# A change to a kernel

A Trainium2 kernel in Tile for eight cores. Each change is traced through the code before it is run; then its result is given, and at the end why.

## The inputs

From the reference program:

~~~python
D_MODEL = 2048
BATCH = 1
SEQ = 256
DEPTH = 1
ATTN_WIDTH = D_MODEL // 2
ATTN_HEAD_DIM = 128
N_ATTN_HEADS = ATTN_WIDTH // ATTN_HEAD_DIM
SSM_WIDTH = D_MODEL - ATTN_WIDTH
SSM_HEAD_DIM = 64
N_SSM_HEADS = SSM_WIDTH // SSM_HEAD_DIM
N_SSM_GROUPS = 2
SSM_HEADS_PER_GROUP = N_SSM_HEADS // N_SSM_GROUPS
D_STATE = 128
SSM_CONV = 4
SSM_CHUNK = 256
SSM_CONV_CH = SSM_WIDTH + 2 * N_SSM_GROUPS * D_STATE
MOBA_BLOCK = 256
MOBA_TOPK = 3
MOBA_Q_CHUNK = 32
REL_BUCKETS = 32
REL_MAX_DIST = 128
FFN_DIM = 5632
FFN_CONV = 3
IN_COLS = 3 * ATTN_WIDTH + 2 * SSM_WIDTH + 2 * N_SSM_GROUPS * D_STATE + N_SSM_HEADS
EPS = 1e-6
kernel_name = 'hymba_moba_ssd_convffn_adaln'
_drawn_inputs = setup_float32
def setup_float32(seed: int = 0) -> dict:
    key = jax.random.key(0)
    ks = jax.random.split(key, 24)
    f32 = jnp.float32
    nrm = lambda k, shape, sc: jax.random.normal(k, shape, f32) * sc
    dt0 = jnp.exp(jax.random.uniform(ks[10], (DEPTH, N_SSM_HEADS), f32)
                  * (math.log(0.1) - math.log(0.001)) + math.log(0.001))
    return {
        'x': nrm(ks[0], (BATCH, SEQ, D_MODEL), 1.0),
        'c': nrm(ks[1], (BATCH, D_MODEL), 1.0),
        'w_ada': nrm(ks[2], (DEPTH, D_MODEL, 6 * D_MODEL), 0.5 * D_MODEL ** -0.5),
        'b_ada': nrm(ks[3], (DEPTH, 6 * D_MODEL), 0.01),
        'norm_mix_g': 1.0 + nrm(ks[4], (DEPTH, D_MODEL), 0.05),
        'w_in': nrm(ks[5], (DEPTH, D_MODEL, IN_COLS), D_MODEL ** -0.5),
        'rel_bias': nrm(ks[6], (REL_BUCKETS, N_ATTN_HEADS), 0.2),
        'attn_norm_g': 1.0 + nrm(ks[7], (DEPTH, ATTN_WIDTH), 0.05),
        'conv_ssm_w': nrm(ks[8], (DEPTH, SSM_CONV, SSM_CONV_CH), SSM_CONV ** -0.5),
        'conv_ssm_b': nrm(ks[9], (DEPTH, SSM_CONV_CH), 0.01),
        'dt_bias': dt0 + jnp.log(-jnp.expm1(-dt0)),
        'a_log': jnp.log(jax.random.uniform(ks[11], (DEPTH, N_SSM_HEADS), f32, 1.0, 16.0)),
        'd_skip': 1.0 + nrm(ks[12], (DEPTH, N_SSM_HEADS), 0.1),
        'ssm_norm_g': 1.0 + nrm(ks[13], (DEPTH, SSM_WIDTH), 0.05),
        'w_out': nrm(ks[14], (DEPTH, ATTN_WIDTH + SSM_WIDTH, D_MODEL), (ATTN_WIDTH + SSM_WIDTH) ** -0.5),
        'norm_ffn_g': 1.0 + nrm(ks[15], (DEPTH, D_MODEL), 0.05),
        'w_up': nrm(ks[16], (DEPTH, D_MODEL, 2 * FFN_DIM), D_MODEL ** -0.5),
        'conv_ffn_w': nrm(ks[17], (DEPTH, FFN_CONV, 2 * FFN_DIM), FFN_CONV ** -0.5),
        'conv_ffn_b': nrm(ks[18], (DEPTH, 2 * FFN_DIM), 0.01),
        'w_down': nrm(ks[19], (DEPTH, FFN_DIM, D_MODEL), FFN_DIM ** -0.5),
        'final_norm_g': 1.0 + nrm(ks[20], (D_MODEL,), 0.05),
    }
def setup_float32(seed=0):
    import zlib
    import numpy as np
    out = dict(_drawn_inputs(seed))
    spreads = {}
    factors = {'b_ada': 3.818,
     'norm_mix_g': 3.261,
     'rel_bias': 2.914,
     'attn_norm_g': 5.412,
     'conv_ssm_b': 21.467,
     'd_skip': 111.785,
     'ssm_norm_g': 4.974,
     'norm_ffn_g': 3.674,
     'conv_ffn_b': 8.0}
    for name, (base, spread) in spreads.items():
        noise = np.random.default_rng([zlib.crc32(name.encode()), seed]).standard_normal(out[name].shape)
        drawn = base * np.exp(spread * noise) if base else spread * noise
        out[name] = __import__('jax').numpy.asarray(drawn.astype(out[name].dtype))
    for name, factor in factors.items():
        out[name] = (out[name] * factor).astype(out[name].dtype)
    return out
def setup_inputs():
    return {k: jnp.asarray(v).astype(jnp.bfloat16) for k, v in setup_float32(0).items()}
~~~

## The kernel

This version passes the check below.

~~~python
import math
import ml_dtypes
import numpy as np
import concourse.bass as bass
from concourse import mybir
BF = mybir.dt.bfloat16
F32 = mybir.dt.float32
AF = mybir.ActivationFunctionType
OP = mybir.AluOpType
AX = mybir.AxisListType
ET = mybir.EngineType
NEG = -1.0e30
EPS = 1e-6
D = 2048
S = 256
KT = 16
FF = 5632
FS = 704
GROUPS = [list(range(8))]
def input_shard_spec():
    c8 = ("core_a", "core_b", "hbm")
    c4 = ("core_b", "hbm")
    return {
        "norm_mix_g": (None, c8),
        "rel_bias": (None, c4),
        "attn_norm_g": (None, c4),
        "ssm_norm_g": (None, c4),
        "dt_bias": (None, c4),
        "a_log": (None, c4),
        "d_skip": (None, c4),
        "w_out": (None, None, c8),
        "norm_ffn_g": (None, c8),
        "w_down": (None, None, c8),
        "final_norm_g": (c8,),
    }
def _const_tables():
    i = np.arange(128)
    ident = np.eye(128, dtype=np.float32)
    flip = np.ascontiguousarray(ident[::-1])
    ones = np.ones((128, 128), np.float32)
    upper = (i[:, None] <= i[None, :]).astype(np.float32)
    big = np.concatenate([ident, flip, upper, ones, upper], axis=1)
    hot = np.zeros((33, 384), np.float32)
    m = np.arange(383)
    dist = 255 - m
    n = np.maximum(dist, 0)
    nf = np.maximum(n, 16).astype(np.float32)
    large = 16 + (np.log(nf / np.float32(16)) / np.float32(math.log(128 / 16)) * np.float32(16)).astype(np.int32)
    large = np.minimum(large, 31)
    bucket = np.where(n < 16, n, large)
    for j in range(383):
        if dist[j] >= 0:
            hot[bucket[j], j] = 1.0
        else:
            hot[32, j] = NEG
    selm = np.zeros((8, 4 * 128), np.float32)
    selm[0:4, 0:128] = 1.0 / 1024
    selm[4:6, 128:256] = 1.0 / 512
    selm[6:8, 256:384] = 1.0 / 512
    selm[:, 384:512] = 1.0 / 2048
    b = ml_dtypes.bfloat16
    return big.astype(b), hot.astype(b), selm.astype(b)
def kernel(tc, ins, outs):
    nc = tc.nc
    big_np, hot_np, sel_np = _const_tables()
    big_d = nc.inline_tensor(big_np, name="k_big")
    hot_d = nc.inline_tensor(hot_np, name="k_hot")
    sel_d = nc.inline_tensor(sel_np, name="k_sel")
    u_d = nc.dram_tensor("u_scratch", [2, 384], BF)
    x, c = ins["x"], ins["c"]
    w_ada, w_in, w_up = ins["w_ada"], ins["w_in"], ins["w_up"]
    w_out, w_down = ins["w_out"], ins["w_down"]
    pid = nc.partition_id()
    sync_dep = mybir.DependencyInfo(mybir.DependencyClass.Sync, mybir.DependencyReason.DATA)
    with (
        tc.sbuf_pool(name="sb", bufs=1) as sb,
        tc.psum_pool(name="ps", bufs=6) as psp,
        tc.psum_pool(name="acc", bufs=1) as accp,
    ):
        cnt = [0]
        def T(shape, dt=BF, name=None, tag=None, **kw):
            cnt[0] += 1
            nm = name or f"t{cnt[0]}"
            return sb.tile(shape, dt, name=nm, tag=tag or nm, **kw)
        def PS(dt=F32, name=None):
            cnt[0] += 1
            return psp.tile([128, 512 if dt == F32 else 1024], dt, name=name or f"p{cnt[0]}", tag="bank")
        dn = [accp.tile([128, 512], F32, name=f"dn{i}") for i in range(2)]
        def busy(n):
            for _ in range(n):
                nc.tensor.matmul(dn[1][:, 0:512], ident, big[:, 0:512], start=True, stop=True)
        def spin(n):
            for _ in range(n):
                nc.tensor.matmul(dn[1][:, 0:1], ident, big[:, 0:1], start=True, stop=True)
        weights = []
        def wload(out, in_, eng=None, depth=4):
            i = (eng or nc.sync).dma_start(out=out, in_=in_)
            if depth and len(weights) >= depth:
                tc.add_manual_dep(i.ins, weights[-depth].ins.name, sync_dep, reason="pace")
            weights.append(i)
            return i
        c_sb = T([16, 128], name="c_sb")
        nc.scalar.dma_start(out=c_sb[:], in_=c[0, :].rearrange("(k p) -> k p", p=128))
        big = T([128, 640], name="big")
        nc.scalar.dma_start(out=big[:], in_=big_d[:, :])
        ident = big[:, 0:128]
        flip = big[:, 128:256]
        upper = big[:, 256:384]
        ones = big[:, 384:512]
        tri_full = big[:, 256:512]
        gmask = big[:, 256:640]
        ada_src = w_ada[0].rearrange("(k p) (n c) -> p k n c", p=128, c=D)
        ada = {}
        def load_ada(kind, depth, parts=range(4), after=None):
            if kind not in ada:
                ada[kind] = T([128, KT, 256], name=f"ada{kind}", tag="ada" if kind != 5 else "H", bufs=3 if kind != 5 else 2)
            t = ada[kind]
            for h in parts:
                i = wload(t[:, 4 * h : 4 * h + 4, :], ada_src[:, 4 * h : 4 * h + 4, kind, bass.ds(pid * 256, 256)], depth=depth)
                if after is not None and h == parts[0]:
                    tc.add_manual_dep(i.ins, after.ins.name, sync_dep, reason="leave the DMA queues to the exchange")
        x_sb = T([128, 2, D], name="x_sb", tag="x0")
        for i in range(2):
            nc.sync.dma_start(out=x_sb[:, i, :], in_=x[0, 128 * i : 128 * i + 128, :])
        load_ada(1, 0)
        rows1 = T([16, 128], name="rows1")
        nc.sync.dma_start(
            out=rows1[0:12, :],
            in_=ins["b_ada"][0].rearrange("(n c) -> n c", c=D)[:, bass.ds(pid * 256, 256)].rearrange("n (i p) -> n i p", p=128),
        )
        nc.sync.dma_start(out=rows1[12:14, :], in_=ins["norm_mix_g"][0].rearrange("(i p) -> i p", p=128))
        nc.sync.dma_start(out=rows1[14:16, :], in_=ins["norm_ffn_g"][0].rearrange("(i p) -> i p", p=128))
        load_ada(0, 0)
        a = pid // 4
        arm_index = {e: 1 - a for e in (ET.PE, ET.Activation, ET.DVE)}
        j4 = pid % 4
        g2 = j4 // 2
        w_in_t = w_in[0].rearrange("(k p) c -> p k c", p=128)
        win = T([128, KT, 768], name="win", tag="A")
        wdt = T([128, KT, 4], name="wdt")
        off = [
            pid * 256 + a * 2048,
            pid * 256 + a * 2048 + 1024,
            nc.s_assert_within((1 - a) * (j4 * 256) + a * (g2 * 128 + 3072) + 2048, 2048, 5248, skip_runtime_bounds_check_because="pid is in range(8)"),
            nc.s_assert_within((1 - a) * (j4 * 256) + a * (g2 * 128 + 3200) + 2176, 2176, 5504, skip_runtime_bounds_check_because="pid is in range(8)"),
        ]
        wid = [256, 256, 128, 128]
        pos = [0, 256, 512, 640]
        def load_win(s_, after=None, parts=range(4)):
            kk = KT // 4
            for h in parts:
                i = wload(
                    win[:, kk * h : kk * h + kk, pos[s_] : pos[s_] + wid[s_]],
                    w_in_t[:, kk * h : kk * h + kk, bass.ds(off[s_], wid[s_])],
                )
                if after is not None and h == parts[0]:
                    tc.add_manual_dep(i.ins, after.ins.name, sync_dep, reason="leave the DMA queues to the exchange")
        load_win(0, parts=range(2))
        hot = T([33, 384], name="hot")
        rel = T([33, 2], name="rel")
        nc.gpsimd.memset(rel[:], 1.0)
        nc.gpsimd.dma_start(out=hot[:], in_=hot_d[:, :])
        nc.gpsimd.dma_start(out=rel[0:32, :], in_=ins["rel_bias"][:, :])
        rows2 = T([24, 128], name="rows2")
        cw = ins["conv_ssm_w"][0]
        cb = ins["conv_ssm_b"]
        nc.gpsimd.dma_start(out=rows2[0:8, :], in_=cw[:, bass.ds(j4 * 256, 256)].rearrange("t (i p) -> t i p", p=128))
        nc.gpsimd.dma_start(out=rows2[8:12, :], in_=cw[:, bass.ds(g2 * 128 + 1024, 128)])
        nc.gpsimd.dma_start(out=rows2[12:16, :], in_=cw[:, bass.ds(g2 * 128 + 1280, 128)])
        nc.gpsimd.dma_start(out=rows2[16:18, :], in_=cb[0:1, bass.ds(j4 * 256, 256)].rearrange("o (i p) -> (o i) p", p=128))
        nc.gpsimd.dma_start(out=rows2[18:19, :], in_=cb[0:1, bass.ds(g2 * 128 + 1024, 128)])
        nc.gpsimd.dma_start(out=rows2[19:20, :], in_=cb[0:1, bass.ds(g2 * 128 + 1280, 128)])
        nc.gpsimd.dma_start(out=rows2[20:22, :], in_=ins["attn_norm_g"][0].rearrange("(i p) -> i p", p=128))
        nc.gpsimd.dma_start(out=rows2[22:24, :], in_=ins["ssm_norm_g"][0].rearrange("(i p) -> i p", p=128))
        xo = T([128, 2, 256], name="xo")
        nc.gpsimd.dma_start(out=xo[:], in_=x[0].rearrange("(i p) d -> p i d", p=128)[:, :, bass.ds(pid * 256, 256)])
        hv = T([128, 3, 4], name="hv")
        for i, nm in enumerate(("dt_bias", "a_log", "d_skip")):
            nc.gpsimd.dma_start(out=hv[:, i, :], in_=bass.AP(ins[nm], 0, [[0, 128], [1, 4]]))
        nc.gpsimd.dma_start(out=wdt[:], in_=w_in_t[:, :, bass.ds(j4 * 4 + 5632, 4)])
        def columns(rows, n, name, dt=F32):
            p = PS(BF)
            nc.tensor.transpose(p[:, 0:n], rows[0:n, :], ident[0:n, 0:n])
            t = T([128, n], dt, name=name)
            nc.vector.tensor_copy(t[:], p[:, 0:n])
            return t
        def mod_dots(kind):
            p = PS()
            for i in range(2):
                for k in range(KT):
                    nc.tensor.matmul(p[:, i : i + 1], ada[kind][:, k, 128 * i : 128 * i + 128], sc[:, k : k + 1], start=(k == 0), stop=(k == KT - 1))
            return p
        def mod_vec(kind):
            p = mod_dots(kind)
            t = T([128, 2], F32, name=f"mod{kind}")
            nc.vector.tensor_tensor(t[:], p[:, 0:2], v1[:, 2 * kind : 2 * kind + 2], op=OP.add)
            return t
        def gather(dst, src, pattern):
            with tc.collective(replica_groups=GROUPS, shared_outs=[dst], sems=1) as cc:
                (recv,) = cc.sems
                inc = cc.remote_dma_broadcast_einops(dst, src, remote_sem=recv, repeat=pattern)
                cc.wait_inc(recv, inc, acquire=[dst])
        mark_t = T([128, 1], F32, name="mark_t")
        def gathers(*triples, marked=None, waits=()):
            mark = None
            with tc.collective(replica_groups=GROUPS, shared_outs=[t[0] for t in triples], sems=len(triples)) as cc:
                incs = []
                waited = 0
                for n, (d, s_, p_) in enumerate(triples):
                    incs.append(cc.remote_dma_broadcast_einops(d, s_, remote_sem=cc.sems[n], repeat=p_, sizes={"q": 4} if "q" in p_ else None))
                    if n == marked:
                        mark = tc.keep_in_program_order(nc.gpsimd.memset(mark_t[:], 0.0))
                    ready = len(triples) if n == len(triples) - 1 else waits[n] if waits else 0
                    for m in range(waited, ready):
                        cc.wait_inc(cc.sems[m], incs[m], acquire=[triples[m][0]])
                    waited = max(waited, ready)
            return mark
        sc = T([128, 16], name="sc")
        ce = T([128, 16], F32, name="ce")
        gs = T([128, 2, 2], F32, name="gs")
        gsa = T([128, 8, 2, 2], F32, name="gsa")
        junk = T([128, D], name="junk", tag="wo")
        ss = T([128, 2], F32, name="ss")
        rs = T([128, 2], F32, name="rs")
        eps_t = T([128, 1], F32, name="eps_t")
        xT = T([128, KT, S], name="xT", tag="H", bufs=2)
        hT = T([128, KT, S], name="hT", tag="H", bufs=2)
        scr = T([128, 8 * 2 * 258], name="scr", tag="E2")
        dg = scr[:, 0:2048].rearrange("p (i c) -> p i c", i=16)
        u_sb = T([2, 384], name="u_sb")
        bias_r = T([128, 2, 256], name="bias_r")
        xoT = T([128, 2, S], name="xoT")
        pad = T([128, 4, 4 + S], name="pad")
        identf = T([128, 128], F32, name="identf")
        with tc.manual_schedule(engines={ET.PE, ET.Activation, ET.DVE, ET.Pool}):
            nc.vector.memset(eps_t[:], EPS)
            nc.gpsimd.memset(pad[:], 0.0)
            nc.gpsimd.tensor_copy(identf[:], ident)
            nc.scalar.preload_act_table_set("natural_log_exp_and_others")
            pc = PS(BF)
            nc.tensor.transpose(pc[:, 0:16], c_sb[:], ident[0:16, 0:16])
            nc.scalar.activation(ce[:], pc[:, 0:16], AF.Exp, scale=-1.0)
            nc.vector.tensor_scalar(ce[:], ce[:], 1.0, None, op0=OP.add)
            nc.vector.reciprocal(ce[:], ce[:])
            nc.vector.tensor_tensor(sc[:], ce[:], pc[:, 0:16], op=OP.mult)
            spin(48)
            busy(12)
            for i in range(2):
                nc.scalar.activation(junk[:], x_sb[:, i, :], AF.Square, accum_out=ss[:, i : i + 1])
                nc.scalar.activation(rs[:, i : i + 1], ss[:, i : i + 1], AF.Ln, bias=eps_t[:], scale=1.0 / D)
                nc.scalar.activation(rs[:, i : i + 1], rs[:, i : i + 1], AF.Exp, scale=-0.5)
                nc.vector.tensor_scalar(x_sb[:, i, :], x_sb[:, i, :], rs[:, i : i + 1], None, op0=OP.mult)
            v1 = columns(rows1, 16, "v1")
            m1 = mod_vec(1)
            nc.vector.scalar_tensor_tensor(gs[:, 0, :], m1[:], 1.0, v1[:, 12:14], op0=OP.add, op1=OP.mult)
            def turn_x(q):
                p = PS(BF)
                for kk in range(4):
                    for i in range(2):
                        k = 4 * q + kk
                        nc.tensor.transpose(p[:, 256 * kk + 128 * i : 256 * kk + 128 * i + 128], x_sb[:, i, 128 * k : 128 * k + 128], ident)
                dst = xT[:, 4 * q : 4 * q + 4, :].rearrange("p k t -> p (k t)")
                if q % 2:
                    nc.vector.tensor_copy(dst, p[:])
                else:
                    nc.scalar.copy(dst, p[:])
            def shift_dots(k0, k1):
                for k in range(k0, k1):
                    for i in range(2):
                        nc.tensor.matmul(p0[i][:, 0:1], ada[0][:, k, 128 * i : 128 * i + 128], sc[:, k : k + 1], start=(k == 0), stop=(k == KT - 1))
            turn_x(0)
            turn_x(1)
            p0 = [PS() for i in range(2)]
            turn_x(2)
            shift_dots(0, 8)
            turn_x(3)
            shift_dots(8, KT)
            for i in range(2):
                gs_done = nc.vector.tensor_tensor(gs[:, 1, i : i + 1], p0[i][:, 0:1], v1[:, i : i + 1], op=OP.add)
            load_win(0, gs_done, parts=(2, 3))
            load_win(2)
            load_win(3)
            load_win(1)
            v2 = columns(rows2, 24, "v2")
            pu = PS()
            nc.tensor.matmul(pu[0:2, 0:384], rel[:], hot[:], start=True, stop=True)
            nc.vector.tensor_copy(u_sb[:], pu[0:2, 0:384])
            gather(gsa[:], gs[:], "R p a b -> S p R a b")
            nc.gpsimd.dma_start(out=u_d[:, :], in_=u_sb[:])
            pxo = PS(BF)
            for dt_ in range(2):
                for i in range(2):
                    nc.tensor.transpose(pxo[:, 256 * dt_ + 128 * i : 256 * dt_ + 128 * i + 128], xo[:, i, 128 * dt_ : 128 * dt_ + 128], ident)
            nc.vector.tensor_copy(xoT[:].rearrange("p a t -> p (a t)"), pxo[:, 0:512])
            busy(5)
            for k in range(KT):
                s1 = gsa[:, k // 2, 0, k % 2 : k % 2 + 1]
                s2 = gsa[:, k // 2, 1, k % 2 : k % 2 + 1]
                if k % 3 == 2:
                    nc.scalar.activation(hT[:, k, :], xT[:, k, :], AF.Identity, bias=s2, scale=s1)
                else:
                    nc.vector.tensor_scalar(hT[:, k, :], xT[:, k, :], s1, s2, op0=OP.mult, op1=OP.add)
            for i in range(8):
                nc.gpsimd.tensor_scalar(dg[:, i, :], ident, v2[:, i : i + 1], None, op0=OP.mult)
            nc.gpsimd.dma_start(out=bias_r[:], in_=bass.AP(u_d, 0, [[1, 128], [384, 2], [1, 256]]))
            for i in range(8, 16):
                nc.gpsimd.tensor_scalar(dg[:, i, :], ident, v2[:, i : i + 1], None, op0=OP.mult)
            sel = T([8, 512], name="sel")
            nc.gpsimd.dma_start(out=sel[:], in_=sel_d[:, :])
            rows3 = T([44, 128], name="rows3")
            fw = ins["conv_ffn_w"][0].rearrange("t (g c) -> t g c", c=FF)
            fb = ins["conv_ffn_b"].rearrange("t (g c) -> t g c", c=FF)
            for g in range(2):
                nc.gpsimd.dma_start(out=rows3[15 * g : 15 * g + 15, :], in_=fw[:, g, bass.ds(pid * FS, 640)].rearrange("t (i p) -> t i p", p=128))
                nc.gpsimd.dma_start(out=rows3[33 + 5 * g : 38 + 5 * g, :], in_=fb[0, g : g + 1, bass.ds(pid * FS, 640)].rearrange("o (i p) -> (o i) p", p=128))
            nc.gpsimd.dma_start(out=rows3[30:33, :].rearrange("t (g c) -> t g c", g=2), in_=fw[:, :, bass.ds(pid * FS + 640, 64)])
            nc.gpsimd.dma_start(out=rows3[43:44, :].rearrange("t (g c) -> t g c", g=2), in_=fb[:, :, bass.ds(pid * FS + 640, 64)])
            fin_g = T([128, 256], name="fin_g")
            nc.gpsimd.dma_start(out=fin_g[:], in_=bass.AP(ins["final_norm_g"], 0, [[0, 128], [1, 256]]))
        load_ada(2, 4)
        load_ada(4, 4)
        load_ada(3, 4)
        wo = T([128, KT, 256], name="wo", tag="wo")
        def load_out(h, after=None):
            i = wload(wo[:, 4 * h : 4 * h + 4, :], w_out[0].rearrange("(k p) c -> p k c", p=128)[:, 4 * h : 4 * h + 4, :])
            if after is not None:
                tc.add_manual_dep(i.ins, after.ins.name, sync_dep, reason="leave the DMA queues to the exchange")
        load_out(0)
        load_out(1)
        load_out(2)
        load_out(3)
        load_ada(5, 4, range(2))
        wu = T([128, KT, 2, FS], name="wu")
        wu_src = w_up[0].rearrange("(k p) (g c) -> p k g c", p=128, c=FF)
        def load_up(c0, c1, after=None, first=0, parts=range(8)):
            for g in range(2):
                for kq in range(4):
                    if 4 * g + kq not in parts:
                        continue
                    i = wload(wu[:, 4 * kq : 4 * kq + 4, g, c0:c1], wu_src[:, 4 * kq : 4 * kq + 4, g, bass.ds(pid * FS + c0, c1 - c0)])
                    if after is not None and 4 * g + kq == first:
                        tc.add_manual_dep(i.ins, after.ins.name, sync_dep, reason="leave the DMA queues to the exchange")
        pay1 = [T([128, S], name=f"pay1_{h}") for h in range(2)]
        st1 = T([1, 2, S], name="st1")
        def proj(p, c0, w=128, o0=0):
            for k in range(KT):
                nc.tensor.matmul(p[:, o0 : o0 + S], win[:, k, c0 : c0 + w], hT[:, k, :], start=(k == 0), stop=(k == KT - 1))
        def hilo(dst, p):
            nc.scalar.copy(dst[:, 0, :], p)
            return nc.vector.tensor_tensor(dst[:, 1, :], p, dst[:, 0, :], op=OP.subtract)
        mods = {k: T([128, 2], F32, name=f"mod{k}") for k in (2, 3, 4, 5)}
        def mod_add(kind, p):
            nc.vector.tensor_tensor(mods[kind][:], p[:, 0:2], v1[:, 2 * kind : 2 * kind + 2], op=OP.add)
        def attn_arm():
            qk = T([128, 4, S], name="qk")
            v_sb = T([128, 2, 256], name="v_sb")
            sq = T([128, 2, S], name="sqa")
            mx = T([128, 4], F32, name="mx")
            sm = T([128, 4], F32, name="sm")
            prs = [T([128, 384], name=f"pr{h}") for h in range(2)]
            pTs = [T([128, 384], name=f"pT{h}") for h in range(2)]
            spans = ((0, 256), (256, 384))
            def qk_proj(m):
                p = PS()
                proj(p, 128 * m)
                if m < 2:
                    nc.scalar.activation(qk[:, m, :], p[:, 0:S], AF.Identity, scale=128.0**-0.5)
                else:
                    nc.vector.tensor_copy(qk[:, m, :], p[:, 0:S])
            def logits(h):
                ps_ = PS()
                nc.tensor.matmul(ps_[:, 0:256], flip, bias_r[:, h, :], start=True, stop=False)
                nc.tensor.matmul(ps_[:, 0:256], qk[:, h, 128:256], qk[:, 2 + h, :], start=False, stop=True)
                nc.tensor.matmul(ps_[:, 256:384], flip, bias_r[:, h, 128:256], start=True, stop=False)
                nc.tensor.matmul(ps_[:, 256:384], qk[:, h, 0:128], qk[:, 2 + h, 0:128], start=False, stop=True)
                for i, (lo, hi) in enumerate(spans):
                    n = 2 * h + i
                    nc.vector.tensor_reduce(mx[:, n : n + 1], ps_[:, lo:hi], axis=AX.X, op=OP.max, negate=True)
                    nc.scalar.activation(prs[h][:, lo:hi], ps_[:, lo:hi], AF.Exp, bias=mx[:, n : n + 1], accum_out=sm[:, n : n + 1])
            def norm(h):
                nc.vector.reciprocal(sm[:, 2 * h : 2 * h + 2], sm[:, 2 * h : 2 * h + 2])
                for i, (lo, hi) in enumerate(spans):
                    nc.vector.tensor_scalar(prs[h][:, lo:hi], prs[h][:, lo:hi], sm[:, 2 * h + i : 2 * h + i + 1], None, op0=OP.mult)
            def vproj(i):
                p = PS()
                for k in range(KT):
                    nc.tensor.matmul(p[:, 0:256], hT[:, k, 128 * i : 128 * i + 128], win[:, k, 512:768], start=(k == 0), stop=(k == KT - 1))
                nc.scalar.copy(v_sb[:, i, :], p[:, 0:256])
            def turn(h):
                pt = PS(BF)
                nc.tensor.transpose(pt[:, 0:128], prs[h][:, 256:384], ident)
                nc.tensor.transpose(pt[:, 128:256], prs[h][:, 0:128], ident)
                nc.tensor.transpose(pt[:, 256:384], prs[h][:, 128:256], ident)
                nc.vector.tensor_copy(pTs[h][:], pt[:, 0:384])
            def pv(h):
                po = PS()
                nc.tensor.matmul(po[:, 0:256], v_sb[:, 0, 128 * h : 128 * h + 128], pTs[h][:, 0:256], start=True, stop=False)
                nc.tensor.matmul(po[:, 128:256], v_sb[:, 1, 128 * h : 128 * h + 128], pTs[h][:, 256:384], start=False, stop=True)
                nc.scalar.activation(sq[:, h, :], po[:, 0:256], AF.Square)
                nc.vector.tensor_scalar(pay1[h][:], po[:, 0:256], v2[:, 20 + h : 21 + h], None, op0=OP.mult)
                nc.tensor.matmul(pstat[0:1, 0:256], ones[:, 0:1], sq[:, h, :], start=(h == 0), stop=(h == 1))
            qk_proj(0)
            qk_proj(1)
            vproj(0)
            vproj(1)
            qk_proj(2)
            logits(0)
            qk_proj(3)
            logits(1)
            norm(0)
            norm(1)
            mod_add(2, mod_dots(2))
            mod_add(4, mod_dots(4))
            pstat = PS()
            turn(0)
            turn(1)
            pv(0)
            pv(1)
            hilo(st1, pstat[0:1, 0:256])
            mod_add(3, mod_dots(3))
            busy(14)
            for _ in range(6):
                nc.vector.memset(sm[:, 0:1], 0.0)
        def ssm_arm():
            dsk = T([128, 2], F32, name="dsk")
            ea = T([128, 4], F32, name="ea")
            nc.scalar.activation(ea[:], hv[:, 1, :], AF.Exp)
            vd = T([128, 2, 4], F32, name="vd")
            va = T([128, 2, 4], F32, name="va")
            dtv = T([128, 2, 4], F32, name="dtv")
            adt = T([128, 2, 4], F32, name="adt")
            ah = T([128, 2, 4], name="ah")
            al = T([128, 2, 4], name="al")
            xbc = T([128, 4, S], name="xbc")
            def conv_in(m, c0):
                p = PS()
                proj(p, c0)
                nc.vector.tensor_copy(pad[:, m, 4 : 4 + S], p[:, 0:S])
            def conv(m):
                p2 = PS()
                for t in range(4):
                    nc.tensor.matmul(p2[:, 0:S], dg[:, (2 * t + m if m < 2 else 4 * m + t), :], pad[:, m, 1 + t : 1 + t + S], start=(t == 0), stop=(t == 3))
                nc.scalar.activation(xbc[:, m, :], p2[:, 0:S], AF.Silu, bias=v2[:, 16 + m : 17 + m])
            conv_in(0, 0)
            pd4 = PS()
            for k in range(KT):
                nc.tensor.matmul(pd4[0:4, 0:S], wdt[:, k, :], hT[:, k, :], start=(k == 0), stop=(k == KT - 1))
            d4 = T([4, S], F32, name="d4")
            nc.scalar.copy(d4[:], pd4[0:4, 0:S])
            conv_in(1, 128)
            pd = PS()
            for i in range(2):
                nc.tensor.transpose(pd[:, 4 * i : 4 * i + 4], d4[:, 128 * i : 128 * i + 128], identf[0:4, 0:4])
            for i in range(2):
                nc.vector.tensor_tensor(vd[:, i, :], pd[:, 4 * i : 4 * i + 4], hv[:, 0, :], op=OP.add)
            nc.scalar.activation(va[:], vd[:], AF.Abs)
            nc.scalar.activation(va[:], va[:], AF.Exp, scale=-1.0)
            nc.scalar.activation(va[:], va[:], AF.Ln, bias=1.0)
            for h in range(4):
                nc.vector.tensor_copy(dsk[64 * (h % 2) : 64 * (h % 2) + 64, h // 2 : h // 2 + 1], hv[64 * (h % 2) : 64 * (h % 2) + 64, 2, h : h + 1])
            nc.vector.scalar_tensor_tensor(dtv[:], vd[:], 0.0, va[:], op0=OP.max, op1=OP.add)
            for i in range(2):
                nc.vector.scalar_tensor_tensor(adt[:, i, :], dtv[:, i, :], -1.0, ea[:], op0=OP.mult, op1=OP.mult)
            nc.vector.tensor_copy(ah[:], adt[:])
            nc.vector.tensor_tensor(al[:], adt[:], ah[:], op=OP.subtract)
            ab = scr[:, 2048:4096].rearrange("p (q i h c) -> p q i h c", q=2, i=2, h=4)
            for q_, srcq in enumerate((ah, al)):
                for i in range(2):
                    nc.vector.tensor_copy(ab[:, q_, i], srcq[:, i, :].unsqueeze(2).to_broadcast([128, 4, 128]))
            conv_in(2, 512)
            pa = PS()
            for q_, srcq in enumerate((ah, al)):
                nc.tensor.matmul(pa[:, 0:4], upper, srcq[:, 0, :], start=(q_ == 0), stop=(q_ == 1))
            for q_, srcq in enumerate((ah, al)):
                nc.tensor.matmul(pa[:, 4:8], ones, srcq[:, 0, :], start=(q_ == 0), stop=False)
                nc.tensor.matmul(pa[:, 4:8], upper, srcq[:, 1, :], start=False, stop=(q_ == 1))
            acs = T([128, 8], F32, name="acs")
            nc.vector.tensor_copy(acs[:], pa[:, 0:8])
            Lt = []
            for h in range(4):
                pe_ = PS()
                for q_ in range(2):
                    nc.tensor.matmul(pe_[:, 0:256], ab[:, q_, 0, h, :], tri_full, start=(q_ == 0), stop=False)
                    nc.tensor.matmul(pe_[:, 128:256], ab[:, q_, 1, h, :], upper, start=False, stop=(q_ == 1))
                e = T([128, 384], F32, name=f"le{h}", tag="le", bufs=2)
                nc.vector.tensor_scalar(e[:, 0:256], pe_[:, 0:256], acs[:, h : h + 1], 0.0, op0=OP.subtract, op1=OP.min)
                nc.vector.tensor_scalar(e[:, 256:384], pe_[:, 128:256], acs[:, 4 + h : 5 + h], 0.0, op0=OP.subtract, op1=OP.min)
                L = T([128, 384], name=f"L{h}")
                nc.scalar.activation(L[:], e[:], AF.Exp)
                Lt.append(L)
            conv(0)
            conv(1)
            conv_in(3, 640)
            conv(2)
            zs = T([128, 2, S], name="zs")
            X = T([128, 2, 4, 64], name="X")
            sq = T([128, 2, S], name="sqs")
            ys = [T([128, S], F32, name=f"y{m}") for m in range(2)]
            pstat = PS()
            def zproj(m):
                p = PS()
                proj(p, 256 + 128 * m)
                nc.scalar.activation(zs[:, m, :], p[:, 0:S], AF.Silu)
            def tokens(m):
                px = PS(BF)
                for i in range(2):
                    nc.tensor.transpose(px[:, 128 * i : 128 * i + 128], xbc[:, m, 128 * i : 128 * i + 128], ident)
                nc.vector.tensor_tensor(
                    X[:, :, 2 * m : 2 * m + 2, :], px[:, 0:256].rearrange("p (i h d) -> p i h d", i=2, h=2),
                    dtv[:, :, 2 * m : 2 * m + 2].unsqueeze(3).to_broadcast([128, 2, 2, 64]), op=OP.mult,
                )
            def mix(m):
                py = PS()
                for hh in range(2):
                    h = 2 * m + hh
                    o = py[64 * hh : 64 * hh + 64, :]
                    nc.tensor.matmul(o[:, 0:256], X[:, 0, h, :], Lt[h][:, 0:256], start=True, stop=False)
                    nc.tensor.matmul(o[:, 128:256], X[:, 1, h, :], Lt[h][:, 256:384], start=False, stop=True)
                nc.vector.scalar_tensor_tensor(ys[m][:], xbc[:, m, :], dsk[:, m : m + 1], py[:, 0:256], op0=OP.mult, op1=OP.add)
            def finish(m):
                nc.vector.tensor_tensor(ys[m][:], ys[m][:], zs[:, m, :], op=OP.mult)
                nc.scalar.activation(sq[:, m, :], ys[m][:], AF.Square)
                nc.vector.tensor_scalar(pay1[m][:], ys[m][:], v2[:, 22 + m : 23 + m], None, op0=OP.mult)
            def stat(m):
                nc.tensor.matmul(pstat[0:1, 0:256], ones[:, 0:1], sq[:, m, :], start=(m == 0), stop=(m == 1))
            zproj(0)
            conv(3)
            tokens(0)
            tokens(1)
            pg = PS()
            nc.tensor.matmul(pg[:, 0:256], xbc[:, 2, 0:128], xbc[:, 3, :], start=True, stop=True)
            nc.tensor.matmul(pg[:, 256:384], xbc[:, 2, 128:256], xbc[:, 3, 128:256], start=True, stop=True)
            G = T([128, 384], name="G")
            nc.vector.tensor_tensor(G[:], pg[:, 0:384], gmask, op=OP.mult)
            for h in range(4):
                nc.vector.tensor_tensor(Lt[h][:], Lt[h][:], G[:], op=OP.mult)
            zproj(1)
            mix(0)
            finish(0)
            mix(1)
            finish(1)
            p2_ = mod_dots(2)
            p4_ = mod_dots(4)
            p3_ = mod_dots(3)
            stat(0)
            stat(1)
            hilo(st1, pstat[0:1, 0:256])
            mod_add(2, p2_)
            mod_add(4, p4_)
            mod_add(3, p3_)
            busy(14)
            nc.scalar.preload_act_table_set("natural_log_exp_and_others")
        with tc.manual_schedule(engines={ET.PE, ET.Activation, ET.DVE}):
            for arm in tc.Switch(arm_index, 2):
                if arm == 1:
                    attn_arm()
                else:
                    ssm_arm()
        ev1 = [T([128, 8, S], name=f"ev1_{h}", tag=f"x{h}") for h in range(2)]
        sv1 = T([8, 2, S], name="sv1")
        sent = gathers(
            (ev1[0][:], pay1[0][:], "R p t -> S p R t"),
            (ev1[1][:], pay1[1][:], "R p t -> S p R t"),
            (sv1[:], st1[:], "R p a t -> S (R p) a t"),
            marked=2,
        )
        mid = tc.manual_schedule(engines={ET.PE, ET.Activation, ET.DVE})
        mid.__enter__()
        gate_m, scale_f, shift_f = mods[2], mods[4], mods[3]
        gsf = T([128, 2], F32, name="gsf")
        nc.vector.scalar_tensor_tensor(gsf[:], scale_f[:], 1.0, v1[:, 14:16], op0=OP.add, op1=OP.mult)
        load_ada(5, 4, range(2, 4), sent)
        load_up(0, 256, parts=range(7))
        xog = T([128, 2, S], F32, name="xog")
        for i in range(2):
            nc.vector.tensor_scalar(xog[:, i, :], xoT[:, i, :], gsf[:, i : i + 1], None, op0=OP.mult)
        def sum_stat(p, n, sv):
            for q_ in range(2):
                nc.tensor.matmul(p, sel[:, 128 * n : 128 * n + 128], sv[:, q_, :], start=(q_ == 0), stop=(q_ == 1))
        def rstd(dst, p):
            nc.scalar.activation(dst, p, AF.Ln, bias=eps_t[:])
            nc.scalar.activation(dst, dst, AF.Exp, scale=-0.5)
        x1 = T([128, 2, S], F32, name="x1")
        pay2 = [T([128, 258], name=f"pay2_{i}") for i in range(2)]
        st2 = T([1, 2, S], name="st2")
        sq2 = T([128, 2, S], name="sq2", tag="sqa")
        for i in range(2):
            nc.vector.tensor_copy(pay2[i][:, 256:258], shift_f[:, i : i + 1].to_broadcast([128, 2]))
        lnv = T([128, 2, S], F32, name="lnv")
        ln0 = T([128, S], F32, name="ln0", tag="v_sb")
        ratio = T([128, 2, S], name="ratio", tag="X")
        R0 = T([128, S], F32, name="R0", tag="bias_r")
        pp = [PS() for i in range(2)]
        def out_mm(r0, r1, i, first, last):
            ks = [(r, h) for h in range(2) for r in range(r0, r1)]
            for q_, (r, h) in enumerate(ks):
                nc.tensor.matmul(
                    pp[i][:, 0:S], wo[:, 2 * r + h, 128 * i : 128 * i + 128], ev1[h][:, r, :],
                    start=(first and q_ == 0), stop=(last and q_ == len(ks) - 1),
                )
        pr0 = PS()
        sum_stat(pr0[:, 0:256], 0, sv1)
        pr1 = PS()
        for g in range(2):
            sum_stat(pr1[:, 256 * g : 256 * g + 256], 1 + g, sv1)
        nc.scalar.activation(ln0[:], pr0[:, 0:256], AF.Ln, bias=eps_t[:])
        for g in range(2):
            nc.scalar.activation(lnv[:, g, :], pr1[:, 256 * g : 256 * g + 256], AF.Ln, bias=eps_t[:])
            nc.vector.tensor_tensor(lnv[:, g, :], lnv[:, g, :], ln0[:], op=OP.subtract)
        for g in range(2):
            nc.scalar.activation(ratio[:, g, :], lnv[:, g, :], AF.Exp, scale=-0.5)
        nc.scalar.activation(R0[:], ln0[:], AF.Exp, scale=-0.5)
        for i in range(2):
            out_mm(0, 4, i, True, False)
        for g in range(2):
            for h in range(2):
                pair = ev1[h][:, 4 + 2 * g : 6 + 2 * g, :]
                nc.vector.tensor_tensor(pair, pair, ratio[:, g : g + 1, :].to_broadcast([128, 2, S]), op=OP.mult)
            for i in range(2):
                out_mm(4 + 2 * g, 6 + 2 * g, i, False, g == 1)
        tm = T([128, 2, S], F32, name="tm", tag="qk")
        for i in range(2):
            x1_near = nc.vector.scalar_tensor_tensor(tm[:, i, :], pp[i][:, 0:S], gate_m[:, i : i + 1], R0[:], op0=OP.mult, op1=OP.mult)
            nc.vector.scalar_tensor_tensor(pay2[i][:, 0:S], tm[:, i, :], gsf[:, i : i + 1], xog[:, i, :], op0=OP.mult, op1=OP.add)
        for i in range(2):
            nc.vector.tensor_tensor(x1[:, i, :], tm[:, i, :], xoT[:, i, :], op=OP.add)
            nc.scalar.activation(sq2[:, i, :], x1[:, i, :], AF.Square)
        v3 = columns(rows3, 44, "v3")
        def tap(t, idx):
            j = 15 * (idx // 5) + 5 * t + idx % 5 if idx < 10 else 30 + t
            return v3[:, j : j + 1]
        wsum = T([128, 11], F32, name="wsum")
        for g0, st_ in ((0, 0), (5, 15)):
            nc.vector.tensor_tensor(wsum[:, g0 : g0 + 5], v3[:, st_ : st_ + 5], v3[:, st_ + 5 : st_ + 10], op=OP.add)
            nc.vector.tensor_tensor(wsum[:, g0 : g0 + 5], wsum[:, g0 : g0 + 5], v3[:, st_ + 10 : st_ + 15], op=OP.add)
        nc.vector.tensor_tensor(wsum[:, 10:11], v3[:, 30:31], v3[:, 31:32], op=OP.add)
        nc.vector.tensor_tensor(wsum[:, 10:11], wsum[:, 10:11], v3[:, 32:33], op=OP.add)
        p5_ = mod_dots(5)
        busy(6)
        pst2 = PS()
        for i in range(2):
            nc.tensor.matmul(pst2[0:1, 0:S], ones[:, 0:1], sq2[:, i, :], start=(i == 0), stop=(i == 1))
        hilo(st2, pst2[0:1, 0:S])
        x1t = T([128, 2, 256], F32, name="x1t", tag="xbc")
        def turn_x1():
            for tt in range(2):
                px1 = PS()
                for i in range(2):
                    nc.tensor.transpose(px1[:, 128 * i : 128 * i + 128], x1[:, i, 128 * tt : 128 * tt + 128], identf[:])
                nc.scalar.copy(x1t[:, tt, :], px1[:, 0:256])
        gfb = T([128, 256], F32, name="gfb", tag="zs")
        gds = [T([128, 128], name=f"gd{g}") for g in range(2)]
        mod_add(5, p5_)
        for g in range(2):
            nc.vector.tensor_scalar(gds[g][:], ident, mods[5][:, g : g + 1], None, op0=OP.mult)
        ev2 = [T([128, 8, 258], name=f"ev2_{i}", tag=f"E{2 + i}") for i in range(2)]
        sv2 = T([8, 2, S], name="sv2")
        sent = gathers(
            (ev2[0][:], pay2[0][:], "R p t -> S p R t"),
            (ev2[1][:], pay2[1][:], "R p t -> S p R t"),
            (sv2[:], st2[:], "R p a t -> S (R p) a t"),
            marked=1,
            waits=(0, 2),
        )
        mid.__exit__(None, None, None)
        load_up(0, 256, sent, 7, parts=(7,))
        load_up(256, 704)
        wd = T([128, 8, 6, 256], name="wd", tag="A")
        wd_src = w_down[0].rearrange("(r f) c -> f r c", r=8)
        for i in range(5):
            for rh in range(2):
                wload(wd[:, 4 * rh : 4 * rh + 4, i, :], wd_src[128 * i : 128 * i + 128, 4 * rh : 4 * rh + 4, :])
        for r in range(8):
            wload(wd[16 * r : 16 * r + 16, 0:4, 5, :], w_down[0, FS * r + 640 : FS * r + 704, :].rearrange("(q p) c -> p q c", q=4))
        Rf = T([128, S], F32, name="Rf")
        wm = T([128, KT, 2, 64], name="wm")
        def up_tile(idx):
            p = PS()
            for q_ in range(KT):
                h, r = q_ // 8, q_ % 8
                k = 2 * r + h
                if idx == 0 and q_ == 8:
                    turn_x1()
                if idx < 5:
                    lhs = wu[:, k, 0, 128 * idx : 128 * idx + 128]
                elif idx < 10:
                    lhs = wu[:, k, 1, 128 * (idx - 5) : 128 * (idx - 5) + 128]
                else:
                    lhs = wm[:, k, :, :].rearrange("p g c -> p (g c)")
                nc.tensor.matmul(p[:, 0:257], lhs, ev2[h][:, r, 0:257], start=(q_ == 0), stop=(q_ == KT - 1))
            return p
        def conv_tile(n, idx, p):
            u = T([128, 4 + S], name=f"u{n}", tag="u", bufs=4)
            nc.vector.tensor_scalar(u[:, 2:4], p[:, 256:257].to_broadcast([128, 2]), -1.0, None, op0=OP.mult)
            bia = T([128, 1], F32, name=f"bia{n}", tag="bia", bufs=4)
            nc.vector.scalar_tensor_tensor(bia[:], p[:, 256:257], wsum[:, idx : idx + 1], v3[:, 33 + idx : 34 + idx], op0=OP.mult, op1=OP.add)
            nc.vector.tensor_tensor(u[:, 4 : 4 + S], p[:, 0:S], Rf[:], op=OP.mult)
            o = T([128, S], name=f"cv{n}", tag="cv", bufs=4)
            if n < 10:
                nc.scalar.activation(o[:], u[:, 4 : 4 + S], AF.Identity, bias=bia[:], scale=tap(2, idx))
            else:
                nc.vector.tensor_scalar(o[:], u[:, 4 : 4 + S], tap(2, idx), bia[:], op0=OP.mult, op1=OP.add)
            nc.vector.scalar_tensor_tensor(o[:], u[:, 3 : 3 + S], tap(1, idx), o[:], op0=OP.mult, op1=OP.add)
            nc.vector.scalar_tensor_tensor(o[:], u[:, 2 : 2 + S], tap(0, idx), o[:], op0=OP.mult, op1=OP.add)
            return o
        evs = {}
        block = []
        n_up = 0
        for j_, i in enumerate(range(6)):
            at = T([128, S], name=f"at{i}", tag=f"L{i}" if i < 4 else None)
            sg = T([128, S], name=f"sg{i}", tag="sg", bufs=2)
            if j_ % 2 == 0:
                evp = T([128, 2, 8, S], name=f"ev3_{j_}", tag="H" if j_ < 4 else "ev3", bufs=2 if j_ < 4 else 1)
            ev = evp[:, j_ % 2]
            if i < 5:
                pg_ = up_tile(i) if i not in (1, 3) else pg_next
                if i == 2:
                    pg_next = up_tile(3)
                pv_ = up_tile(5 + i)
                if i == 0:
                    pg_next = up_tile(1)
                    prf = PS()
                    sum_stat(prf[:, 0:256], 3, sv2)
                    rstd(Rf[:], prf[:, 0:256])
                    tc.keep_in_program_order(nc.scalar.preload_act_table(AF.Silu))
                og = conv_tile(n_up, i, pg_)
                ov = conv_tile(n_up + 1, 5 + i, pv_)
                if i == 1:
                    for g in range(2):
                        tc.keep_in_program_order(nc.scalar.copy(wm[:, :, g, :], wu[:, :, g, 640:704]))
                n_up += 2
                nc.scalar.activation(sg[:], og[:], AF.Silu)
                nc.vector.tensor_tensor(at[:], sg[:], ov[:], op=OP.mult)
            else:
                om = conv_tile(n_up, 10, up_tile(10))
                n_up += 1
                vv = T([64, S], name="vlow")
                nc.vector.tensor_copy(vv[:], om[64:128, :])
                nc.scalar.activation(sg[0:64, :], om[0:64, :], AF.Silu)
                nc.vector.tensor_tensor(at[0:64, :], sg[0:64, :], vv[:], op=OP.mult)
            evs[i] = ev
            if i < 5:
                block.append((ev, at[:], "R p t -> S p R t"))
            else:
                block.append((ev[:, 0:4, :], at[0:64, :], "R (q p) t -> S (R p) q t"))
        with tc.manual_schedule(engines={ET.Pool}):
            gathers(*block, waits=(0, 0, 0, 3, 3))
        tc.keep_in_program_order(nc.scalar.preload_act_table_set("natural_log_exp_and_others"))
        order = (0, 1, 2, 3, 4, 5)
        def down(tt, tiles):
            for i in tiles:
                ev = evs[i]
                n_ = 8 if i < 5 else 4
                for r in range(n_):
                    nc.tensor.matmul(
                        dn[tt][:, 0:256], ev[:, r, 128 * tt : 128 * tt + 128], wd[:, r, i, :],
                        start=(i == 0 and r == 0), stop=(i == order[-1] and r == n_ - 1),
                    )
        with tc.manual_schedule(engines={ET.PE, ET.DVE}):
            down(0, order[:3])
            pgf = PS()
            for g in range(2):
                nc.tensor.matmul(pgf[:, 128 * g : 128 * g + 128], ones, gds[g][:], start=True, stop=True)
            nc.vector.tensor_copy(gfb[:], pgf[:, 0:256])
            down(1, order[:2])
            down(0, order[3:])
            down(1, order[2:])
        ot = T([128, 2, 8, 256], name="ot", tag="wo")
        pay4, ev4, st4, stat4, sf = [], [], [], [], []
        for tt in range(2):
            pay4.append(T([128, 256], name=f"pay4_{tt}"))
            ev4.append(T([128, 8, 256], name=f"ev4_{tt}", tag=f"x{tt}"))
            st4.append(T([128, 8], F32, name=f"st4_{tt}"))
            stat4.append(T([128, 1], F32, name=f"stat4_{tt}"))
            sf.append(T([128, 1], F32, name=f"sf{tt}"))
        def residual(tt):
            jk = T([128, 256], name=f"jk{tt}")
            x2 = T([128, 256], F32, name=f"x2_{tt}", tag=f"y{tt}")
            nc.vector.tensor_tensor(x2[:], dn[tt][:, 0:256], gfb[:], op=OP.mult)
            nc.vector.tensor_tensor(x2[:], x2[:], x1t[:, tt, :], op=OP.add)
            nc.vector.tensor_tensor(pay4[tt][:], x2[:], fin_g[:], op=OP.mult)
            nc.scalar.activation(jk[:], x2[:], AF.Square, accum_out=stat4[tt][:])
        def exchange(tt, spans):
            gathers(
                (st4[tt][:], stat4[tt][:], "R p a -> S p (R a)"),
                *[(ev4[tt][lo:hi], pay4[tt][lo:hi, :], "R p t -> S p R t") for lo, hi in spans],
            )
        def last_rstd(tt):
            nc.vector.tensor_reduce(sf[tt][:], st4[tt][:], axis=AX.X, op=OP.add)
            nc.scalar.activation(sf[tt][:], sf[tt][:], AF.Ln, bias=eps_t[:], scale=1.0 / D)
            nc.scalar.activation(sf[tt][:], sf[tt][:], AF.Exp, scale=-0.5)
        def scale_dve(tt, lo, hi):
            nc.vector.tensor_scalar(ot[lo:hi, tt, 0:6, :], ev4[tt][lo:hi, 0:6, :], sf[tt][lo:hi], None, op0=OP.mult)
        def scale_act(tt, lo, hi):
            nc.scalar.activation(ot[lo:hi, tt, 6:8, :], ev4[tt][lo:hi, 6:8, :], AF.Identity, scale=sf[tt][lo:hi])
        def store(tt, lo, hi):
            nc.sync.dma_start(out=outs[0][0, 128 * tt + lo : 128 * tt + hi, :], in_=ot[lo:hi, tt].rearrange("p r d -> p (r d)"))
        halves = ((0, 64), (64, 128))
        with tc.manual_schedule(engines={ET.DVE, ET.Activation}):
            residual(0)
            exchange(0, ((0, 128),))
            last_rstd(0)
            scale_act(0, 0, 128)
            residual(1)
            scale_dve(0, 0, 128)
            exchange(1, halves)
            store(0, 0, 128)
            last_rstd(1)
            for lo, hi in halves:
                scale_dve(1, lo, hi)
                scale_act(1, lo, hi)
                store(1, lo, hi)
~~~

## The check

Each version is built for the chip and then run in the instruction-level simulator with its race detector on. The run must end, and the outputs must be finite and agree with the reference within bounds. A version can fail by a data race, a semaphore race, a deadlock, NaN or inf, wrong values, a read of memory that it has not written, or a refusal by the build. The simulator fills memory that was never written with NaN and refuses most reads of bytes that still belong to an earlier tile. Tile gives a tile its slot at its first write; tiles of one tag take their slots in the order in which the code first writes them, while other ready work may be reordered; a deadlock over slots is found when the kernel is built.

## Change 1, to the kernel above

~~~diff
--- before.py
+++ after.py
@@ -725,9 +725,6 @@
                     tc.keep_in_program_order(nc.scalar.preload_act_table(AF.Silu))
                 og = conv_tile(n_up, i, pg_)
                 ov = conv_tile(n_up + 1, 5 + i, pv_)
-                if i == 1:
-                    for g in range(2):
-                        tc.keep_in_program_order(nc.scalar.copy(wm[:, :, g, :], wu[:, :, g, 640:704]))
                 n_up += 2
                 nc.scalar.activation(sg[:], og[:], AF.Silu)
                 nc.vector.tensor_tensor(at[:], sg[:], ov[:], op=OP.mult)
@@ -744,6 +741,8 @@
             else:
                 block.append((ev[:, 0:4, :], at[0:64, :], "R (q p) t -> S (R p) q t"))
         with tc.manual_schedule(engines={ET.Pool}):
+            for g in range(2):
+                nc.gpsimd.tensor_copy(wm[:, :, g, :], wu[:, :, g, 640:704])
             gathers(*block, waits=(0, 0, 0, 3, 3))
         tc.keep_in_program_order(nc.scalar.preload_act_table_set("natural_log_exp_and_others"))
         order = (0, 1, 2, 3, 4, 5)
~~~

### Trace

1. Hunk 1 removes, from iteration `i == 1` of the up-projection loop, two ScalarE copies (g = 0, 1) of `wu[:, :, g, 640:704]` into `wm[:, :, g, :]`, each kept in program order. Hunk 2 adds two GpSimd `tensor_copy` instructions with the same operands, placed after the loop, inside `tc.manual_schedule(engines={ET.Pool})` and ahead of `gathers(*block, ...)`. The buffers touched are `wm` (its own tag `wm`, bufs=1, [128, 16, 2, 64] bf16) and `wu`. No PSUM bank, shape or index changes.

2. Operand legality. Both operands are SBUF bf16. Each source and destination slice is [128, 16, 64] with a 64-element inner run. `wm[:, :, 0, :]` covers columns 0..63 of each k row and `wm[:, :, 1, :]` covers 64..127, so the two copies fill `wm` completely. The Trainium skill's GPSIMD page lists `tensor_copy` among that engine's operations and bars it only from PSUM, so the engine is legal. That suspicion closes.

3. Source data. Is `wu[..., 640:704]` loaded before the new copies? `load_up(256, 704)` is traced before the loop, and 640..704 lies in that span for both g, all eight parts. The copies are traced later and depend on those DMAs as readers. The source is written before it is read.

4. Space. `wm` takes 16*2*64*2 = 4096 bytes per partition in both versions; no tile is added. Nothing grows.

5. Readers of `wm`. The only one is `up_tile` with idx = 10: `lhs = wm[:, k, :, :].rearrange("p g c -> p (g c)")`, then `nc.tensor.matmul(p[:, 0:257], lhs, ev2[h][:, r, 0:257], ...)`, sixteen times, k = 2r + h. Where is it called? In the loop's else branch: `om = conv_tile(n_up, 10, up_tile(10))`.

6. Loop by hand. i = 0 calls `up_tile(0)`, `up_tile(5)` and `up_tile(1)`; all read `wu`. i = 1 uses `pg_next` and `up_tile(6)`; before the change the two copies were traced here, ahead of every `wm` read. i = 2 calls `up_tile(2)`, `up_tile(3)`, `up_tile(7)`; i = 3 calls `up_tile(8)`; i = 4 calls `up_tile(4)` and `up_tile(9)`. i = 5 calls `up_tile(10)`: q_ = 0 reads `wm[:, 0]`, q_ = 7 reads `wm[:, 14]`, q_ = 8 reads `wm[:, 1]`, q_ = 15 reads `wm[:, 15]`. The loop then ends, and only afterwards are the new copies traced.

7. Is there another writer of `wm` before those matmuls? `wm = T([128, KT, 2, 64], name="wm")` declares it without a write. No memset, DMA or other copy names `wm`. Its tag is private, so no earlier tile's data stands in for it either. After the change, the first instruction on `wm` is a matmul read of a tile with no writer.

8. Could the scheduler hoist the Pool copies above the matmuls? Dependencies are recorded from accesses in traced order. The matmul comes first, so the pair is write-after-read: the copy must wait for the sixteen reads. Reordering is open only to independent ready work, and this pair is dependent. The manual schedule on Pool fixes Pool's own order and adds no edge from copy to matmul. The gap is therefore present on every schedule.

9. Does the gather order close or worsen it? The last triple of `block` sends `at[0:64, :]`, derived from `om`, itself from `up_tile(10)`. The Pool copies precede all six sends on Pool and wait for `up_tile(10)`, so they would also delay the first five sends. That chain runs matmul, copy, gathers; among those it has no cycle, so the late position costs only time.

10. How the fault appears. A tile takes its slot at its first write, which here follows the reads; the matmuls name a tile not yet written. Any bytes they fetch are unwritten, NaN in the simulator, and would flow through `om` and `at` to the output. A build that stops on the slot of an unwritten tile is a second possible form, which the printed lines do not decide.

11. Weighing. Engine legality, source loading and space close. The read of `wm` ahead of its only writer is certain on every schedule and comes before any effect of the NaN downstream. The forecast is a failure as a read of memory never written.

Verdict before the run: it reads memory that it has not written, or goes out of bounds (chance of passing: 3 in 100).

### Result

The version read memory that it had not written, or went out of bounds.

~~~text
concourse.bass_interp.WorkerFailure: Worker process crashed during simulation: 1 (exit code 1), 2 (exit code 1), 3 (exit code 1), 4 (exit code 1), 5 (exit code 1), 6 (exit code 1), 7 (exit code 1), 8 (exit code 1)
Worker 1 raised RuntimeError: Attempt to read data for sbuf tensor wm_1376 (id: 115) accessed memory that's uninitialized
(The other workers' errors are in this exception's `raised`, and on stderr.)
~~~

## Trying a fix

Step 7 already found this fault: `wm_1376` in the message is `wm`, read uninitialized by `up_tile(10)` before its only writers. The repair has to trace the two GpSimd copies ahead of that call; iteration `i == 1`, where the ScalarE copies stood, does so and keeps the engine change.

~~~diff
--- before.py
+++ after.py
@@ -726,4 +726,7 @@
                 og = conv_tile(n_up, i, pg_)
                 ov = conv_tile(n_up + 1, 5 + i, pv_)
+                if i == 1:
+                    for g in range(2):
+                        tc.keep_in_program_order(nc.gpsimd.tensor_copy(wm[:, :, g, :], wu[:, :, g, 640:704]))
                 n_up += 2
                 nc.scalar.activation(sg[:], og[:], AF.Silu)
@@ -742,6 +745,4 @@
                 block.append((ev[:, 0:4, :], at[0:64, :], "R (q p) t -> S (R p) q t"))
         with tc.manual_schedule(engines={ET.Pool}):
-            for g in range(2):
-                nc.gpsimd.tensor_copy(wm[:, :, g, :], wu[:, :, g, 640:704])
             gathers(*block, waits=(0, 0, 0, 3, 3))
         tc.keep_in_program_order(nc.scalar.preload_act_table_set("natural_log_exp_and_others"))
~~~

Both copies now precede all sixteen reads, so the matmuls depend on them and `wm` is full. The new risk is Pool's order: the copies wait for `load_up(256, 704)`, which is paced behind `sent`, a Pool memset in the earlier exchange. That memset and its sends come first, and the six later sends follow, so no cycle appears. Space is unchanged and the copied values are the same bf16 numbers. Chance of passing: 92 in 100.

The patched version passed the check.

The run confirms that filling `wm` at `i == 1` on GpSimd closes the fault and exposes no second one; the patched version was not run on a chip. This is a cure: the matmuls now depend on the copies. It gives up only the change's late place after the loop. No run tested a hunk alone, nor whether `tc.keep_in_program_order` is needed on Pool. The printed code shows no other place to mend.

## Why change 1 failed

The deciding rule is Tile's tracking of each tile's accesses: dependencies follow the order in which accesses are traced, so a read traced before any write has nothing to wait for. Before the change, the two ScalarE copies at `i == 1` protected the matmuls. A chip would be harmed too, since the stationary operand would be leftover SBUF bytes and the last up-projection tile would be wrong (not run).

The trace in hindsight. Steps 5 to 8 decided it, and they hold. Step 10 left open whether the build would stop on a tile without a first write; the result settles that the program was built and the simulator refused the read itself, before any NaN could travel. Step 9's claim that the late copies lead to no cycle is consistent with the first run reaching simulation. The patched version passed with the copies still on GpSimd, so step 2's finding that the engine is legal holds as well.

To carry over. When a change moves the instruction that fills a tile to another place in the code, on the same engine or another, find the tile's first reader in program order, inside helper functions too, and check that the fill is still traced before it.
